# A change to a kernel

A Trainium2 kernel in Tile. Each change is traced through the code before it is run; then its result is given, and at the end why.

## The inputs

From the reference program:

~~~python
D_MODEL = 1024
BATCH = 1
SEQ = 1024
DEPTH = 1
RET_HEADS = 8
RET_DK = 64
RET_DV = 128
RET_CHUNK = 128
ROPE_BASE = 10000.0
SB_HEADS = 8
SB_DH = 64
SB_BLOCK = 128
PEER_HEADS = 8
N_KEYS = 128
N_EXPERTS = N_KEYS * N_KEYS
PEER_TOPK = 16
PEER_DKEY = 256
PEER_CHUNK = 128
EPS = 1e-6
RET_QK = RET_HEADS * RET_DK
RET_V = RET_HEADS * RET_DV
SB_W = SB_HEADS * SB_DH
IN_SIZES = (RET_QK, RET_QK, RET_V, RET_V, SB_W, SB_W, SB_W, D_MODEL, D_MODEL)
IN_WIDTH = sum(IN_SIZES)
kernel_name = 'hybrid_retention_stickbreak_peer'
_drawn_inputs = setup_inputs
def setup_inputs(seed: int = 0) -> dict:
    key = jax.random.key(seed)
    ks = jax.random.split(key, 17)
    f = jnp.float32
    nrm = lambda k, shape, s: jax.random.normal(k, shape, f) * s
    gain = lambda k, shape: 1.0 + 0.02 * jax.random.normal(k, shape, f)
    return {
        'x': jax.random.normal(ks[0], (BATCH, SEQ, D_MODEL), f),
        'norm_attn': gain(ks[1], (DEPTH, D_MODEL)),
        'w_in': nrm(ks[2], (DEPTH, D_MODEL, IN_WIDTH), D_MODEL ** -0.5),
        'ret_q_norm': gain(ks[3], (DEPTH, RET_DK)),
        'ret_k_norm': gain(ks[4], (DEPTH, RET_DK)),
        'ret_group_norm': gain(ks[5], (DEPTH, RET_V)),
        'sb_q_norm': gain(ks[6], (DEPTH, SB_DH)),
        'sb_k_norm': gain(ks[7], (DEPTH, SB_DH)),
        'w_branch_ret': nrm(ks[8], (DEPTH, RET_V, D_MODEL), RET_V ** -0.5),
        'w_branch_sb': nrm(ks[9], (DEPTH, SB_W, D_MODEL), SB_W ** -0.5),
        'w_out': nrm(ks[10], (DEPTH, D_MODEL, D_MODEL), D_MODEL ** -0.5),
        'norm_ffn': gain(ks[11], (DEPTH, D_MODEL)),
        'peer_w_q': nrm(ks[12], (DEPTH, D_MODEL, PEER_HEADS * PEER_DKEY), D_MODEL ** -0.5),
        'peer_sub_keys_1': nrm(ks[13], (DEPTH, N_KEYS, PEER_DKEY // 2), (PEER_DKEY // 2) ** -0.5),
        'peer_sub_keys_2': nrm(ks[14], (DEPTH, N_KEYS, PEER_DKEY // 2), (PEER_DKEY // 2) ** -0.5),
        'peer_u': nrm(ks[15], (DEPTH, N_EXPERTS, D_MODEL), D_MODEL ** -0.5),
        'peer_v': nrm(ks[16], (DEPTH, N_EXPERTS, D_MODEL), PEER_HEADS ** -0.5),
    }
def setup_inputs(seed=0):
    import zlib
    import numpy as np
    out = dict(_drawn_inputs(seed))
    spreads = {}
    factors = {'ret_q_norm': 3.516,
     'ret_k_norm': 11.625,
     'ret_group_norm': 10.359,
     'sb_q_norm': 22.538,
     'sb_k_norm': 25.818,
     'norm_ffn': 9.863}
    for name, (base, spread) in spreads.items():
        noise = np.random.default_rng([zlib.crc32(name.encode()), seed]).standard_normal(out[name].shape)
        drawn = base * np.exp(spread * noise) if base else spread * noise
        out[name] = __import__('jax').numpy.asarray(drawn.astype(out[name].dtype))
    for name, factor in factors.items():
        out[name] = (out[name] * factor).astype(out[name].dtype)
    return out
~~~

## The kernel

This version passes the check below. Parts that the changes do not touch are left out, as marked.

~~~python
import math
from contextlib import ExitStack
import concourse.bass as bass
import concourse.tile as tile
from concourse import mybir
from concourse._compat import with_exitstack
F32 = mybir.dt.float32
F32R = mybir.dt.float32r
BF16 = mybir.dt.bfloat16
I32 = mybir.dt.int32
U32 = mybir.dt.uint32
AF = mybir.ActivationFunctionType
OP = mybir.AluOpType
AX = mybir.AxisListType
PSUM = bass.MemoryType.PSUM
DRAM = bass.MemoryType.DRAM
D = 1024
S = 1024
P = 128
KT = D // P
NB = S // P
H = 8
NKEY = 128
TOPK = 16
EPS = 1e-6
NCAND = [TOPK // (a + 1) for a in range(TOPK)]
OFFC = [sum(NCAND[:a]) for a in range(TOPK)]
NC_ALL = sum(NCAND)
PAIRS = [(a, a + 1, NCAND[a]) for a in range(8)] + [(8, 16, 1)]
C_RQ, C_RK, C_RV, C_RG, C_SQ, C_SK, C_SV, C_GA, C_GB = 0, 512, 1024, 2048, 3072, 3584, 4096, 4608, 5632
GROUPS = [(0, 3), (3, 6), (6, 8)]
N_GATHER = 3
def hpos(h):
    u = (h % 2) * 4 + h // 2
    return slice(u * P, (u + 1) * P)
PACE = [5.5, 3.3]
@with_exitstack
def layer(ctx: ExitStack, tc: tile.TileContext, a: dict, out: bass.AP, dbg=None, stop=None):
    nc = tc.nc
    V, A, G, T, DQ = nc.vector, nc.scalar, nc.gpsimd, nc.tensor, nc.sync
    dram = ctx.enter_context(tc.tile_pool(name="dram", bufs=1, space=DRAM))
    const = ctx.enter_context(tc.tile_pool(name="const", bufs=1))
    gat = ctx.enter_context(tc.tile_pool(name="gat", bufs=1))
    small = ctx.enter_context(tc.tile_pool(name="small", bufs=2))
    def load_const(pool, name, shape, dt=F32):
        t = pool.tile(shape, dt, name="c_" + name)
        DQ.dma_start(t, a[name])
        return t
    def row_bcast(pool, name, n):
        t = pool.tile([P, n], F32, name="b_" + name)
        DQ.dma_start(t, bass.AP(tensor=a[name].tensor, offset=a[name].offset, ap=[[0, P], [1, n]]))
        return t
    ident = load_const(const, "ident", [P, P])
    iota = load_const(const, "iota", [P, P])
    def per_block(name, shape):
        return [dram.tile(shape, F32, name=f"{name}{b}") for b in range(NB)]
# ... lines 57 to 60 left out
    ND = (NB - N_GATHER) * P
    d_hT = [[dram.tile([P, ND], F32, name=f"d_hT{u}_{k}") for k in range(KT)] for u in range(2)]
    d_G = dram.tile([P, P, ND], F32, name="d_G")
    ready = []
    g_idx = [gat.tile([P, P], I32, name=f"g_idx{b}") for b in range(N_GATHER)]
    g_gate = [gat.tile([P, P], F32, name=f"g_gate{b}") for b in range(N_GATHER)]
    SETS = {AF.Exp: "natural_log_exp_and_others", AF.Ln: "natural_log_exp_and_others",
# ... lines 68 to 71 left out
    def act(out, in_, func, **kw):
        s = SETS.get(func)
        if s is not None and s != table["set"]:
            load = A.preload_act_table_set(s)
            for n in table["since"]:
                tc.add_manual_dep(load.ins, n, order, reason="table")
            table.update(set=s, load=load.ins.name, since=[])
        i = A.activation(out=out, in_=in_, func=func, **kw)
        if s is not None:
            tc.add_manual_dep(i.ins, table["load"], order, reason="table")
            table["since"].append(i.ins.name)
        return i
    def rstd_of(ss, n, inv):
        m = small.tile([P, n], F32, name="rs_m")
        y = small.tile([P, n], F32, name="rs_y")
        t = small.tile([P, n], F32, name="rs_t")
        V.tensor_scalar(m, ss, inv, EPS, op0=OP.mult, op1=OP.add)
        act(out=t, in_=m, func=AF.Ln)
        act(out=y, in_=t, func=AF.Exp, scale=-0.5)
        for _ in range(2):
            V.tensor_tensor(t, y, y, op=OP.mult)
            V.tensor_tensor(t, t, m, op=OP.mult)
            V.tensor_scalar(t, t, -0.5, 1.5, op0=OP.mult, op1=OP.add)
            V.tensor_tensor(y, y, t, op=OP.mult)
        return y
    def mm3(o, l, r, start, stop):
        T.matmul(o, l[0], r[0], start=start, stop=False)
        T.matmul(o, l[0], r[1], start=False, stop=False)
        T.matmul(o, l[1], r[0], start=False, stop=stop)
    def mixed(*streams):
        had = [0.0] * len(streams)
        live = set(range(len(streams)))
        while live:
            i = min(live, key=lambda j: (had[j], j))
            try:
                c = next(streams[i])
            except StopIteration:
                live.discard(i)
                continue
            had[i] += c
            yield c
    def main():
        es = ExitStack()
        cb = es.enter_context(tc.tile_pool(name="cbase", bufs=1))
        hp = es.enter_context(tc.tile_pool(name="heap", bufs=1))
        ps = es.enter_context(tc.tile_pool(name="ps", bufs=1, space=PSUM))
        NW, NB12, NT4 = 2, 7, 8
        def b12(shape, dt=F32, name="b12"):
            return hp.tile(shape, dt, name=name, tag="b12", bufs=NB12)
        def t4(shape, dt=F32, name="t4"):
            return hp.tile(shape, dt, name=name, tag="t4", bufs=NT4)
        def bank(tag="mm"):
            return ps.tile([P, 512], F32, name=tag, tag=tag, bufs={"mm": 2, "b": 3, "z": 2, "c": 1}[tag])
        s_gt = load_const(cb, "s_gt", [P, P])
        s_neg = load_const(cb, "s_neg", [P, P])
        dmask = load_const(cb, "dmask", [P, H, P])
        qdec = load_const(cb, "qdec", [P, 4, P])
# ... lines 129 to 131 left out
        g_grp = load_const(cb, "ret_group_norm", [P, H])
# ... lines 133 to 137 left out
        state = cb.tile([P, 4, P], F32, name="state")
        V.tensor_scalar(g_sq, g_sq, 0.125, None, op0=OP.mult)
        V.tensor_scalar(gk, gk, 0.125, None, op0=OP.mult)
        def split_w(src, kt):
            hi = hp.tile([P, kt, 256], F32R, name="wh", bufs=NW)
            lo = hp.tile([P, kt, 256], F32R, name="wl", bufs=NW)
            sv = src.rearrange("(k p) n -> p k n", p=P)
            for k0 in range(0, kt, 2):
                raw = hp.tile([P, 2, 256], F32, name="wraw", bufs=3)
                DQ.dma_start(raw, sv[:, k0:k0 + 2])
                A.copy(hi[:, k0:k0 + 2], raw)
                V.tensor_sub(lo[:, k0:k0 + 2], raw, hi[:, k0:k0 + 2])
            return hi, lo
        def rms(rows, gain=None):
            nb = len(rows)
            ss = small.tile([P, nb], F32, name="n_ss")
            for i, x in enumerate(rows):
                sq = hp.tile([P, D], BF16, name="n_sq", tag="k2", bufs=2)
                act(out=sq, in_=x, func=AF.Square, accum_out=ss[:, i:i + 1])
            r = rstd_of(ss, nb, 1.0 / D)
            for i, x in enumerate(rows):
                if gain is None:
                    V.tensor_scalar(x, x, r[:, i:i + 1], None, op0=OP.mult)
                else:
                    V.scalar_tensor_tensor(x, x, r[:, i:i + 1], gain, op0=OP.mult, op1=OP.mult)
        def split_T(xs, gain, dst):
            n = len(xs) * P
            for k in range(KT):
# ... lines 166 to 171 left out
                else:
                    act(out=dst[0][:, k], in_=p[:, :n], func=AF.Copy, scale=gain[:, k:k + 1])
                    V.scalar_tensor_tensor(dst[1][:, k], p[:, :n], gain[:, k:k + 1], dst[0][:, k],
                                           op0=OP.mult, op1=OP.subtract)
        def rows_w(src, i, w):
            p = bank()
            c = slice(i * P, (i + 1) * P)
            for u in range(2):
                for k in range(KT):
                    mm3(p[:, u * 256:(u + 1) * 256], (src[0][:, k, c], src[1][:, k, c]),
                        (w[u][0][:, k], w[u][1][:, k]), k == 0, k == KT - 1)
            return p
        def cols_w(w, u, src, kt, p, n):
            c = slice(u * P, (u + 1) * P)
            for k in range(kt):
                mm3(p[:, :n], (w[0][:, k, c], w[1][:, k, c]), (src[0][:, k], src[1][:, k]), k == 0, k == kt - 1)
            return p
        def group(b0, b1):
# ... lines 190 to 201 left out
            def win2(col):
                return [split_w(a["w_in"][:, col + c:col + c + 256], KT) for c in (0, 256)]
            def qk(col, dst, gain=None):
# ... lines 205 to 211 left out
                ss = small.tile([P, nb * 8], F32, name="qk_ss")
# ... lines 213 to 216 left out
                if gain is None:
                    for i in range(nb):
                        DQ.dma_start(dst[b0 + i], rr[:, i])
                    return
                tab = t4([P, 4, nb, 64], name="rope")
                for u, n in enumerate(("cos", "sin")):
                    DQ.dma_start(tab[:, u], a[n][b0 * P:b1 * P].rearrange("(b p) d -> p b d", p=P))
                gb = gain.unsqueeze(1)
                V.tensor_tensor(tab[:, 2], tab[:, 0], gb.to_broadcast([P, nb, 64]), op=OP.mult)
                for lo, hi in ((0, 32), (32, 0)):
                    V.tensor_tensor(tab[:, 3, :, lo:lo + 32], tab[:, 1, :, lo:lo + 32],
                                    gb[:, :, hi:hi + 32].to_broadcast([P, nb, 32]), op=OP.mult)
                o = b12([P, nb, 8, 64], name="qk_o")
                for i in range(nb):
                    cs, sn = (tab[:, 2 + u, i].unsqueeze(1).to_broadcast([P, 8, 64]) for u in range(2))
                    V.tensor_tensor(o[:, i], raw[:, i], cs, op=OP.mult)
                    G.tensor_tensor(sq[:, i, :, 0:32], raw[:, i, :, 32:64], sn[:, :, 0:32], op=OP.mult)
                    G.tensor_tensor(sq[:, i, :, 32:64], raw[:, i, :, 0:32], sn[:, :, 32:64], op=OP.mult)
                    V.tensor_tensor(o[:, i], o[:, i], sq[:, i], op=OP.add)
                    DQ.dma_start(dst[b0 + i], o[:, i].rearrange("p h d -> p (h d)"))
            def vv(col, dst, c):
                w = win2(col)
                raw = b12([P, nb, 512], name="vv")
                for i in range(nb):
                    A.copy(raw[:, i], rows_w(xnT, i, w))
                    DQ.dma_start(dst[b0 + i][:, c:c + 512], raw[:, i])
            for f in ((qk, C_SQ, d_sq), (qk, C_SK, d_sk), (vv, C_SV, d_sv, 0)):
                f[0](*f[1:])
                yield 5.2 * nb
            sbT = b12([P, 2, 4, nt], F32R, name="sbT")
            y_n = None
            def stick():
                nk = b1
                for pr in range(4):
                    pc = slice(pr * P, (pr + 1) * P)
                    vp = t4([P, nk, P], name="vp")
                    for b in range(nk):
                        DQ.dma_start(vp[:, b], d_sv[b][:, pc])
                    kS = b12([P, 2, nk * P], F32R, name="kS")
                    qS = b12([P, 2, 2, nt], F32R, name="qS")
                    for hh in range(2):
                        hc = slice(pr * P + hh * 64, pr * P + hh * 64 + 64)
                        for src, nn, f0, isk in ((d_sk, nk, 0, True), (d_sq, nb, b0, False)):
                            for i0 in range(0, nn, 4):
                                n = min(4, nn - i0)
                                dup = hp.tile([P, 4, 2, 64], F32, name="dup", tag="k2", bufs=2)
                                for i in range(n):
                                    for r in range(2):
                                        DQ.dma_start(dup[:, i, r], src[f0 + i0 + i][:, hc])
                                p = bank("b")
                                for i in range(n):
# ... lines 268 to 279 left out
                    for i in range(nb):
# ... lines 281 to 285 left out
                        for hh in range(2):
                            zs = t4([P, D], name="zs")
                            l = t4([P, D], name="sl")
                            for c in range(0, wd, 512):
                                e = min(wd, c + 512)
                                z = bank("z")
                                T.matmul(z[:, :e - c], qS[:, 0, hh, ts], kS[:, hh, c:e], start=True, stop=False)
                                T.matmul(z[:, :e - c], qS[:, 1, hh, ts], kS[:, hh, c:e], start=False, stop=True)
                                A.copy(zs[:, c:e], z[:, :e - c])
                            zz, ll = zs[:, :wd], l[:, :wd]
                            act(out=ll, in_=zz, func=AF.Abs)
                            act(out=ll, in_=ll, func=AF.Exp, scale=-1.0)
                            act(out=ll, in_=ll, func=AF.Ln, bias=1.0)
                            V.scalar_tensor_tensor(ll, zz, 0.0, ll, op0=OP.max, op1=OP.add)
                            G.tensor_tensor(l[:, dg], l[:, dg], s_gt, op=OP.mult)
                            V.tensor_tensor_scan(ll[:, ::-1], ll[:, ::-1], ll[:, ::-1], 0.0, op0=OP.add, op1=OP.bypass)
                            V.tensor_tensor(ll, zz, ll, op=OP.subtract)
                            G.tensor_tensor(l[:, dg], l[:, dg], s_neg, op=OP.add)
                            act(out=ll, in_=ll, func=AF.Exp)
                            w = zs.rearrange("p (j t) -> p j t", t=P)
                            for j0 in range(0, b + 1, 4):
                                n = min(4, b + 1 - j0)
                                p = bank("b")
                                for j in range(n):
                                    T.transpose(p[:, j * P:(j + 1) * P], l[:, (j0 + j) * P:(j0 + j + 1) * P], ident)
                                A.copy(w[:, j0:j0 + n], p[:, :n * P].rearrange("p (j t) -> p j t", t=P))
                            wT.append(w)
                        o = bank("c")[:, :P]
# ... lines 314 to 317 left out
                        A.copy(sbT[:, 0, pr, ts], o)
                        V.tensor_tensor(sbT[:, 1, pr, ts], o, sbT[:, 0, pr, ts], op=OP.subtract)
                        yield 2.0 + 0.3 * (b + 1)
            def other():
                nonlocal y_n
                for f in ((qk, C_RQ, d_rq, gq), (qk, C_RK, d_rk, gk), (vv, C_RV, d_rv, 0),
                          (vv, C_RV + 512, d_rv, 512)):
                    f[0](*f[1:])
                    yield 5.2 * nb
                y_n = b12([P, nb, D], name="y_n")
                for i in range(nb):
                    b = b0 + i
                    rqk = t4([P, 2, 512], name="rqk")
                    rv = t4([P, D], name="rv")
                    DQ.dma_start(rqk[:, 0], d_rq[b])
                    DQ.dma_start(rqk[:, 1], d_rk[b])
                    DQ.dma_start(rv, d_rv[b])
                    rkd = hp.tile([P, H, 64], F32, name="rkd", tag="k2", bufs=2)
                    G.tensor_tensor(rkd, rqk[:, 1].rearrange("p (h d) -> p h d", d=64),
                                    kdec.unsqueeze(2).to_broadcast([P, H, 64]), op=OP.mult)
                    tq = b12([P, 3, 4, P], name="tq")
                    rqT, rkT, qdT = tq[:, 0], tq[:, 1], tq[:, 2]
                    for u, dst in ((0, rqT), (1, rkT)):
                        p = bank("b")
                        for r in range(4):
                            T.transpose(p[:, r * P:(r + 1) * P], rqk[:, u, r * P:(r + 1) * P], ident)
                        pv = p.rearrange("p (r t) -> p r t", t=P)
                        A.copy(dst, pv)
                        if b and not u:
                            V.tensor_tensor(qdT, pv, qdec, op=OP.mult)
                    mv = small.tile([P, H, 2], F32, name="mv")
                    sT = t4([P, H, P], name="sT")
# ... lines 350 to 357 left out
                    for e in range(2):
# ... lines 359 to 361 left out
                        for u in range(4):
                            h = 2 * u + e
                            yo = y[:, u * P:(u + 1) * P]
                            T.matmul(yo, sT[:, 4 * e + u], rv[:, h * P:(h + 1) * P], start=True, stop=not b)
                            if b:
                                T.matmul(yo, qdT[r, u], state[r, u], start=False, stop=True)
                            st = small.tile([P, 6], F32, name="bst", bufs=4)
                            V.bn_stats(st, yo)
                            V.bn_aggr(mv[:, h], st)
                    var = small.tile([P, H], F32, name="var")
                    V.tensor_copy(var, mv[:, :, 1])
                    rs = rstd_of(var, H, 1.0)
                    for h in range(H):
                        V.tensor_scalar(y_n[:, i, h * P:(h + 1) * P], ys[h % 2][:, (h // 2) * P:(h // 2 + 1) * P],
                                        mv[:, h, 0:1], rs[:, h:h + 1], op0=OP.subtract, op1=OP.mult)
                    if b < NB - 1:
                        kv = bank("c")
                        for h in range(H):
                            r = slice(64 * (h % 2), 64 * (h % 2) + 64)
                            T.matmul(kv[r, (h // 2) * P:(h // 2 + 1) * P], rkd[:, h], rv[:, h * P:(h + 1) * P],
                                     start=True, stop=True)
                        for r in range(4):
                            kvr = kv[:, r * P:(r + 1) * P]
                            if b == 0:
                                V.tensor_copy(state[:, r], kvr)
                            else:
                                V.scalar_tensor_tensor(state[:, r], state[:, r], cdec[:, r:r + 1], kvr,
                                                       op0=OP.mult, op1=OP.add)
                    yield 8.0
            yield from mixed(stick(), other())
            retT = hl("retT")
            for h in range(H):
                if h % 2 == 0:
                    w = split_w(a["w_in"][:, C_RG + h * P:C_RG + h * P + 256], KT)
                p = cols_w(w, h % 2, xnT, KT, bank(), nt)
                sl = t4([P, nt], name="silu")
                act(out=sl, in_=p[:, :nt], func=AF.Silu)
                pt = bank("b")
                for i in range(nb):
                    T.transpose(pt[:, i * P:(i + 1) * P], y_n[:, i, h * P:(h + 1) * P], ident)
                V.scalar_tensor_tensor(sl, pt[:, :nt], g_grp[:, h:h + 1], sl, op0=OP.mult, op1=OP.mult)
                A.copy(retT[0][:, h], sl)
                G.tensor_tensor(retT[1][:, h], sl, retT[0][:, h], op=OP.subtract)
                yield 1.35 * nb
            mixT = hl("mixT")
            for br in range(2):
                wsrc, src, kt, gcol = ((a["w_branch_ret"], retT, 8, C_GA),
                                       (a["w_branch_sb"], (sbT[:, 0], sbT[:, 1]), 4, C_GB))[br]
                for d in range(KT):
                    if d % 2 == 0:
                        wg = split_w(a["w_in"][:, gcol + d * P:gcol + d * P + 256], KT)
                        w = split_w(wsrc[:, d * P:d * P + 256], kt)
                    pg = cols_w(wg, d % 2, xnT, KT, bank(), nt)
                    sg = t4([P, nt], name="sig")
                    act(out=sg, in_=pg[:, :nt], func=AF.Sigmoid)
                    pb = cols_w(w, d % 2, src, kt, bank("z"), nt)
                    m0, m1 = (m[:, d] for m in mixT)
                    V.tensor_tensor(sg, sg, pb[:, :nt], op=OP.mult)
                    if br:
                        V.tensor_tensor(sg, sg, m0.bitcast(F32), op=OP.add)
                        V.tensor_tensor(sg, sg, m1.bitcast(F32), op=OP.add)
                    A.copy(m0, sg)
                    G.tensor_tensor(m1, sg, m0, op=OP.subtract)
                    yield 1.95 * nb if br else 2.6 * nb
            xs = []
            for i in range(nb):
                t = t4([P, D], name="x_in2")
                DQ.dma_start(t, a["x"][(b0 + i) * P:(b0 + i + 1) * P])
                xs.append(t)
            for c in range(0, D, 512):
                w = [split_w(a["w_out"][:, c + u:c + u + 256], KT) for u in (0, 256)]
                for i in range(nb):
                    V.tensor_tensor(xs[i][:, c:c + 512], xs[i][:, c:c + 512], rows_w(mixT, i, w), op=OP.add)
# ... lines 435 to 455 left out
            for q in range(2 * H):
                if q % 2 == 0:
                    w = split_w(a["peer_w_q"][:, q * P:q * P + 256], KT)
                qT = hp.tile([P, nt], F32, name="qT", bufs=2)
# ... lines 460 to 463 left out
                for i in range(nb):
# ... lines 465 to 467 left out
                    rest = small.tile([P, NKEY], F32, name="rest")
# ... lines 469 to 474 left out
            def tail():
                indf = t4([P, nb, 2, H, TOPK], name="indf")
                V.tensor_copy(indf.rearrange("p b u h k -> p (b u h k)"), ind.rearrange("p b u h k -> p (b u h k)"))
                for i in range(nb):
# ... lines 479 to 493 left out
                    ts = small.tile([P, H, TOPK], F32, name="ts", bufs=1)
                    pos = small.tile([P, H, TOPK], U32, name="pos", bufs=1)
                    for h in range(H):
                        rest = small.tile([P, NC_ALL], F32, name="rest2")
# ... lines 498 to 502 left out
                    gt = small.tile([P, H, TOPK], F32, name="gt", bufs=1)
                    sm = small.tile([P, H], F32, name="sm")
                    V.tensor_tensor(gt, ts, ts[:, :, 0:1].to_broadcast([P, H, TOPK]), op=OP.subtract)
                    act(out=gt, in_=gt, func=AF.Exp)
                    V.tensor_reduce(sm, gt, axis=AX.X, op=OP.add)
                    V.reciprocal(sm, sm)
                    gg = g_gate[b] if b < N_GATHER else gt.rearrange("p h k -> p (h k)")
                    V.tensor_tensor(gg.rearrange("p (h k) -> p h k", k=TOPK), gt,
                                    sm.unsqueeze(2).to_broadcast([P, H, TOPK]), op=OP.mult)
                    posf = small.tile([P, H, TOPK], F32, name="posf", bufs=1)
                    V.tensor_copy(posf, pos)
                    idx = small.tile([P, H, TOPK], F32, name="idx", bufs=1)
                    for h0 in range(0, H, 3):
                        hn = min(3, H - h0)
                        hs = slice(h0, h0 + hn)
                        eq = b12([P, hn, TOPK, NC_ALL], name="eq")
                        V.tensor_tensor(eq, iota[:, 0:NC_ALL].unsqueeze(1).unsqueeze(1).to_broadcast([P, hn, TOPK, NC_ALL]),
                                        posf[:, hs].unsqueeze(3).to_broadcast([P, hn, TOPK, NC_ALL]), op=OP.is_equal)
                        G.tensor_tensor(eq, eq, ci[:, hs].unsqueeze(2).to_broadcast([P, hn, TOPK, NC_ALL]), op=OP.mult)
                        V.tensor_reduce(idx[:, hs], eq, axis=AX.X, op=OP.add)
                    if b < N_GATHER:
                        V.tensor_copy(g_idx[b], idx.rearrange("p h k -> p (h k)"))
                        ready.append(b)
                        yield 15.0
                        continue
                    ii = small.tile([P, 2, P], I32, name="ii", bufs=1)
                    V.tensor_copy(ii[:, 0], idx.rearrange("p h k -> p (h k)"))
                    V.tensor_single_scalar(ii[:, 1], ii[:, 0], NKEY - 1, op=OP.bitwise_and)
                    V.tensor_single_scalar(ii[:, 0], ii[:, 0], 7, op=OP.logical_shift_right)
                    jf = small.tile([P, 2, P], F32, name="jf", bufs=1)
                    V.tensor_copy(jf, ii)
                    p = bank("b")
                    T.transpose(p[:, 0:P], jf[:, 0], ident)
                    T.transpose(p[:, P:2 * P], jf[:, 1], ident)
                    T.transpose(p[:, 2 * P:3 * P], gg, ident)
                    sl = small.tile([P, 3, P], F32, name="sl3", bufs=1)
                    A.copy(sl, p[:, 0:3 * P].rearrange("p (u t) -> p u t", t=P))
                    DQ.dma_start(d_sel[b], sl)
                    yield 15.0
            tails.append(tail())
        def hot(b0, b1, tb, stage_of, bank_of, sel_of, o1_of, o2_of):
            for b in range(b0, b1):
                sel = sel_of()
                DQ.dma_start(sel, d_sel[b])
                for s0 in range(0, P, tb):
                    stage = stage_of()
                    for t0 in range(s0, s0 + tb, 8):
                        o2 = o2_of()
                        io = iota.unsqueeze(1).to_broadcast([P, 8, P])
                        V.tensor_tensor(o2, io, sel[:, 1, t0:t0 + 8].unsqueeze(2).to_broadcast([P, 8, P]),
                                        op=OP.is_equal)
                        for h0 in (0, 4):
                            p = bank_of()
                            o1 = o1_of()
                            for u in range(4):
                                t = t0 + h0 + u
                                V.tensor_scalar(o1[:, u], iota, sel[:, 0, t:t + 1], sel[:, 2, t:t + 1],
                                                op0=OP.is_equal, op1=OP.mult)
                                T.matmul(p[:, u * P:(u + 1) * P], o2[:, h0 + u], o1[:, u], start=True, stop=True)
                            A.copy(stage[:, :, t0 - s0 + h0:t0 - s0 + h0 + 4], p.rearrange("p (u i) -> p i u", i=P))
                        yield 2.4
                    at = (b - N_GATHER) * P + s0
                    DQ.dma_start(d_G[:, :, at:at + tb].rearrange("i j t -> j i t"), stage)
        def early_hot(b0, b1):
            return hot(max(b0, N_GATHER), b1, 16, lambda: b12([P, P, 16], name="stage"), lambda: bank("b"),
                       lambda: t4([P, 3, P], name="sel"),
                       lambda: hp.tile([P, 4, P], F32, name="o1", tag="k2", bufs=2),
                       lambda: t4([P, 8, P], name="o2"))
        tails = []
        for gi, (b0, b1) in enumerate(GROUPS):
            streams = [group(b0, b1)]
            if gi:
                def behind(k, t):
                    yield from t
                    if stop is None:
                        yield from early_hot(*GROUPS[k])
                streams.append(behind(gi - 1, tails.pop()))
            yield from mixed(*streams)
        if tails:
            yield from tails.pop()
        es.close()
        if stop in ("base", "route"):
            return
        with ExitStack() as g:
            kp = g.enter_context(tc.tile_pool(name="dk", bufs=1))
            nbd = NB - N_GATHER
            CH = 4
            TH = ND // 2 if ND > 512 else ND
            hT = [kp.tile([P, KT, ND], F32R, name=f"dhT{u}") for u in range(2)]
# ... lines 592 to 594 left out
            y = kp.tile([P, nbd, D], F32, name="y")
            for b in range(nbd):
                DQ.dma_start(y[:, b], d_x1[N_GATHER + b])
            with ExitStack() as g2:
                work = g2.enter_context(tc.tile_pool(name="ohw", bufs=2))
                stp = g2.enter_context(tc.tile_pool(name="ohs", bufs=2))
                ps = g2.enter_context(tc.tile_pool(name="ohp", bufs=4, space=PSUM))
                yield from hot(max(GROUPS[-1][0], N_GATHER), NB, 64, lambda: stp.tile([P, P, 64], F32, name="stage"),
                               lambda: ps.tile([P, 512], F32, name="oh"), lambda: stp.tile([P, 3, P], F32, name="sel"),
                               lambda: work.tile([P, 4, P], F32, name="o1"), lambda: work.tile([P, 8, P], F32, name="o2"))
            up = g.enter_context(tc.tile_pool(name="du", bufs=2))
            ps = g.enter_context(tc.tile_pool(name="dps", bufs=2, space=PSUM))
            yield "dense"
            def acts(c):
                ur = up.tile([P, KT, P], F32, name="ur")
                uh = up.tile([P, KT, P], F32R, name="uh")
                ul = up.tile([P, KT, P], F32R, name="ul")
                DQ.dma_start(ur, a["peer_uT"][c])
                A.copy(uh, ur)
                G.tensor_sub(ul, ur, uh)
                vr = up.tile([P, D], F32, name="vr")
                vh = up.tile([P, D], F32R, name="vh", bufs=CH + 1)
                vl = up.tile([P, D], F32R, name="vl", bufs=CH + 1)
                DQ.dma_start(vr, a["peer_v"][c * P:(c + 1) * P])
                A.copy(vh, vr)
                V.tensor_sub(vl, vr, vh)
                gg = up.tile([P, ND], F32, name="gg")
                DQ.dma_start(gg, d_G[c])
                ga = up.tile([P, ND], F32, name="ga", bufs=1)
                ah = up.tile([P, ND], F32R, name="ah", bufs=CH + 1)
                al = up.tile([P, ND], F32R, name="al", bufs=CH + 1)
                p = ps.tile([P, 1024], F32, name="h")
                for k in range(KT):
                    for j, t0 in enumerate(range(0, ND, TH)):
                        mm3(p[:, j * 512:j * 512 + TH], (uh[:, k], ul[:, k]),
                            (hT[0][:, k, t0:t0 + TH], hT[1][:, k, t0:t0 + TH]), k == 0, k == KT - 1)
                for j, t0 in enumerate(range(0, ND, TH)):
                    act(out=ga[:, t0:t0 + TH], in_=p[:, j * 512:j * 512 + TH], func=AF.Gelu_apprx_tanh)
                V.tensor_tensor(ga, ga, gg, op=OP.mult)
                A.copy(ah, ga)
                G.tensor_tensor(al, ga, ah, op=OP.subtract)
                return ah, al, vh, vl
            def outs(parts):
                for b in range(nbd):
                    bs = slice(b * P, (b + 1) * P)
                    for f in range(2):
                        p = ps.tile([P, 512], F32, name="yo", bufs=4)
                        ds = slice(f * 512, f * 512 + 512)
                        for u, (ah, al, vh, vl) in enumerate(parts):
                            mm3(p, (ah[:, bs], al[:, bs]), (vh[:, ds], vl[:, ds]), u == 0, u == len(parts) - 1)
                        V.tensor_tensor(y[:, b, ds], y[:, b, ds], p, op=OP.add)
# ... lines 646 to 658 left out
    def gather():
        def rows(tab, b, s):
            t = gat.tile([P, D], F32, name="row", bufs=4)
            G.indirect_dma_start(out=t, out_offset=None, in_=tab,
                                 in_offset=bass.IndirectOffsetOnAxis(ap=g_idx[b][:, s:s + 1], axis=0))
            return t
        for b in range(N_GATHER):
            x = gat.tile([P, D], F32, name="g_hn", tag="g_x")
            DQ.dma_start(x, d_hn[b])
            h = gat.tile([P, P], F32, name="g_h")
# ... lines 669 to 674 left out
            acc = gat.tile([P, D], F32, name="g_acc", tag="g_x")
# ... lines 676 to 743 left out
def kernel(**inputs):
# ... lines 745 to 749 left out
    for name, v in host_arrays(inputs).items():
        v = np.ascontiguousarray(v)
        arrays["in_" + name] = v
        aps[name] = nc.dram_tensor("in_" + name, v.shape, mybir.dt.from_np(v.dtype), kind="ExternalInput").ap()
    out = nc.dram_tensor("out_dram", (S, D), F32, kind="ExternalOutput").ap()
# ... lines 755 to 759 left out
~~~

## The check

Each version is built for the chip and then run in the instruction-level simulator with its race detector on. The run must end, and the outputs must be finite and agree with the reference within bounds. A version can fail by a data race, a semaphore race, a deadlock, NaN or inf, wrong values, a read of memory that it has not written, or a refusal by the build. The simulator fills memory that was never written with NaN and refuses most reads of bytes that still belong to an earlier tile. Tile gives a tile its slot at its first write; tiles of one tag take their slots in the order in which the code first writes them, while other ready work may be reordered; a deadlock over slots is found when the kernel is built.

## Change 1, to the kernel above

~~~diff
--- before.py
+++ after.py
@@ -33,6 +33,7 @@
 def hpos(h):
     u = (h % 2) * 4 + h // 2
     return slice(u * P, (u + 1) * P)
+TAIL = 28.0
 PACE = [5.5, 3.3]
 @with_exitstack
 def layer(ctx: ExitStack, tc: tile.TileContext, a: dict, out: bass.AP, dbg=None, stop=None):
@@ -102,9 +103,9 @@
         had = [0.0] * len(streams)
         live = set(range(len(streams)))
         while live:
-            i = min(live, key=lambda j: (had[j], j))
+            i = min(live, key=lambda j: (had[j] / streams[j][1], j))
             try:
-                c = next(streams[i])
+                c = next(streams[i][0])
             except StopIteration:
                 live.discard(i)
                 continue
@@ -115,7 +116,7 @@
         cb = es.enter_context(tc.tile_pool(name="cbase", bufs=1))
         hp = es.enter_context(tc.tile_pool(name="heap", bufs=1))
         ps = es.enter_context(tc.tile_pool(name="ps", bufs=1, space=PSUM))
-        NW, NB12, NT4 = 2, 7, 8
+        NW, NB12, NT4 = 2, 6, 11
         def b12(shape, dt=F32, name="b12"):
             return hp.tile(shape, dt, name=name, tag="b12", bufs=NB12)
         def t4(shape, dt=F32, name="t4"):
@@ -226,14 +227,13 @@
                 for lo, hi in ((0, 32), (32, 0)):
                     V.tensor_tensor(tab[:, 3, :, lo:lo + 32], tab[:, 1, :, lo:lo + 32],
                                     gb[:, :, hi:hi + 32].to_broadcast([P, nb, 32]), op=OP.mult)
-                o = b12([P, nb, 8, 64], name="qk_o")
                 for i in range(nb):
                     cs, sn = (tab[:, 2 + u, i].unsqueeze(1).to_broadcast([P, 8, 64]) for u in range(2))
-                    V.tensor_tensor(o[:, i], raw[:, i], cs, op=OP.mult)
                     G.tensor_tensor(sq[:, i, :, 0:32], raw[:, i, :, 32:64], sn[:, :, 0:32], op=OP.mult)
                     G.tensor_tensor(sq[:, i, :, 32:64], raw[:, i, :, 0:32], sn[:, :, 32:64], op=OP.mult)
-                    V.tensor_tensor(o[:, i], o[:, i], sq[:, i], op=OP.add)
-                    DQ.dma_start(dst[b0 + i], o[:, i].rearrange("p h d -> p (h d)"))
+                    V.tensor_tensor(raw[:, i], raw[:, i], cs, op=OP.mult)
+                    V.tensor_tensor(raw[:, i], raw[:, i], sq[:, i], op=OP.add)
+                    DQ.dma_start(dst[b0 + i], rr[:, i])
             def vv(col, dst, c):
                 w = win2(col)
                 raw = b12([P, nb, 512], name="vv")
@@ -297,10 +297,10 @@
                             act(out=ll, in_=ll, func=AF.Exp, scale=-1.0)
                             act(out=ll, in_=ll, func=AF.Ln, bias=1.0)
                             V.scalar_tensor_tensor(ll, zz, 0.0, ll, op0=OP.max, op1=OP.add)
-                            G.tensor_tensor(l[:, dg], l[:, dg], s_gt, op=OP.mult)
+                            V.tensor_tensor(l[:, dg], l[:, dg], s_gt, op=OP.mult)
                             V.tensor_tensor_scan(ll[:, ::-1], ll[:, ::-1], ll[:, ::-1], 0.0, op0=OP.add, op1=OP.bypass)
                             V.tensor_tensor(ll, zz, ll, op=OP.subtract)
-                            G.tensor_tensor(l[:, dg], l[:, dg], s_neg, op=OP.add)
+                            V.tensor_tensor(l[:, dg], l[:, dg], s_neg, op=OP.add)
                             act(out=ll, in_=ll, func=AF.Exp)
                             w = zs.rearrange("p (j t) -> p j t", t=P)
                             for j0 in range(0, b + 1, 4):
@@ -324,7 +324,7 @@
                           (vv, C_RV + 512, d_rv, 512)):
                     f[0](*f[1:])
                     yield 5.2 * nb
-                y_n = b12([P, nb, D], name="y_n")
+                y_n = []
                 for i in range(nb):
                     b = b0 + i
                     rqk = t4([P, 2, 512], name="rqk")
@@ -335,8 +335,9 @@
                     rkd = hp.tile([P, H, 64], F32, name="rkd", tag="k2", bufs=2)
                     G.tensor_tensor(rkd, rqk[:, 1].rearrange("p (h d) -> p h d", d=64),
                                     kdec.unsqueeze(2).to_broadcast([P, H, 64]), op=OP.mult)
-                    tq = b12([P, 3, 4, P], name="tq")
-                    rqT, rkT, qdT = tq[:, 0], tq[:, 1], tq[:, 2]
+                    tq = t4([P, 2, 4, P], name="tq")
+                    rqT, rkT = tq[:, 0], tq[:, 1]
+                    qdT = hp.tile([P, 4, P], F32, name="qdT", tag="k2", bufs=2)
                     for u, dst in ((0, rqT), (1, rkT)):
                         p = bank("b")
                         for r in range(4):
@@ -368,11 +369,12 @@
                             st = small.tile([P, 6], F32, name="bst", bufs=4)
                             V.bn_stats(st, yo)
                             V.bn_aggr(mv[:, h], st)
+                    y_n.append(t4([P, D], name="y_n"))
                     var = small.tile([P, H], F32, name="var")
                     V.tensor_copy(var, mv[:, :, 1])
                     rs = rstd_of(var, H, 1.0)
                     for h in range(H):
-                        V.tensor_scalar(y_n[:, i, h * P:(h + 1) * P], ys[h % 2][:, (h // 2) * P:(h // 2 + 1) * P],
+                        V.tensor_scalar(y_n[i][:, h * P:(h + 1) * P], ys[h % 2][:, (h // 2) * P:(h // 2 + 1) * P],
                                         mv[:, h, 0:1], rs[:, h:h + 1], op0=OP.subtract, op1=OP.mult)
                     if b < NB - 1:
                         kv = bank("c")
@@ -388,25 +390,9 @@
                                 V.scalar_tensor_tensor(state[:, r], state[:, r], cdec[:, r:r + 1], kvr,
                                                        op0=OP.mult, op1=OP.add)
                     yield 8.0
-            yield from mixed(stick(), other())
-            retT = hl("retT")
-            for h in range(H):
-                if h % 2 == 0:
-                    w = split_w(a["w_in"][:, C_RG + h * P:C_RG + h * P + 256], KT)
-                p = cols_w(w, h % 2, xnT, KT, bank(), nt)
-                sl = t4([P, nt], name="silu")
-                act(out=sl, in_=p[:, :nt], func=AF.Silu)
-                pt = bank("b")
-                for i in range(nb):
-                    T.transpose(pt[:, i * P:(i + 1) * P], y_n[:, i, h * P:(h + 1) * P], ident)
-                V.scalar_tensor_tensor(sl, pt[:, :nt], g_grp[:, h:h + 1], sl, op0=OP.mult, op1=OP.mult)
-                A.copy(retT[0][:, h], sl)
-                G.tensor_tensor(retT[1][:, h], sl, retT[0][:, h], op=OP.subtract)
-                yield 1.35 * nb
+            yield from mixed((stick(), 4 * (1 + nb * (2.3 + 0.3 * b1))), (other(), nb * (4 * 5.2 + 8)))
             mixT = hl("mixT")
-            for br in range(2):
-                wsrc, src, kt, gcol = ((a["w_branch_ret"], retT, 8, C_GA),
-                                       (a["w_branch_sb"], (sbT[:, 0], sbT[:, 1]), 4, C_GB))[br]
+            def branch(wsrc, src, kt, gcol, more):
                 for d in range(KT):
                     if d % 2 == 0:
                         wg = split_w(a["w_in"][:, gcol + d * P:gcol + d * P + 256], KT)
@@ -417,12 +403,28 @@
                     pb = cols_w(w, d % 2, src, kt, bank("z"), nt)
                     m0, m1 = (m[:, d] for m in mixT)
                     V.tensor_tensor(sg, sg, pb[:, :nt], op=OP.mult)
-                    if br:
+                    if more:
                         V.tensor_tensor(sg, sg, m0.bitcast(F32), op=OP.add)
                         V.tensor_tensor(sg, sg, m1.bitcast(F32), op=OP.add)
                     A.copy(m0, sg)
                     G.tensor_tensor(m1, sg, m0, op=OP.subtract)
-                    yield 1.95 * nb if br else 2.6 * nb
+                    yield 2.6 * nb if more else 1.95 * nb
+            yield from branch(a["w_branch_sb"], (sbT[:, 0], sbT[:, 1]), 4, C_GB, False)
+            retT = hl("retT")
+            for h in range(H):
+                if h % 2 == 0:
+                    w = split_w(a["w_in"][:, C_RG + h * P:C_RG + h * P + 256], KT)
+                p = cols_w(w, h % 2, xnT, KT, bank(), nt)
+                sl = t4([P, nt], name="silu")
+                act(out=sl, in_=p[:, :nt], func=AF.Silu)
+                pt = bank("b")
+                for i in range(nb):
+                    T.transpose(pt[:, i * P:(i + 1) * P], y_n[i][:, h * P:(h + 1) * P], ident)
+                V.scalar_tensor_tensor(sl, pt[:, :nt], g_grp[:, h:h + 1], sl, op0=OP.mult, op1=OP.mult)
+                A.copy(retT[0][:, h], sl)
+                G.tensor_tensor(retT[1][:, h], sl, retT[0][:, h], op=OP.subtract)
+                yield 1.35 * nb
+            yield from branch(a["w_branch_ret"], retT, 8, C_GA, True)
             xs = []
             for i in range(nb):
                 t = t4([P, D], name="x_in2")
@@ -512,18 +514,18 @@
                     posf = small.tile([P, H, TOPK], F32, name="posf", bufs=1)
                     V.tensor_copy(posf, pos)
                     idx = small.tile([P, H, TOPK], F32, name="idx", bufs=1)
-                    for h0 in range(0, H, 3):
-                        hn = min(3, H - h0)
-                        hs = slice(h0, h0 + hn)
-                        eq = b12([P, hn, TOPK, NC_ALL], name="eq")
-                        V.tensor_tensor(eq, iota[:, 0:NC_ALL].unsqueeze(1).unsqueeze(1).to_broadcast([P, hn, TOPK, NC_ALL]),
-                                        posf[:, hs].unsqueeze(3).to_broadcast([P, hn, TOPK, NC_ALL]), op=OP.is_equal)
-                        G.tensor_tensor(eq, eq, ci[:, hs].unsqueeze(2).to_broadcast([P, hn, TOPK, NC_ALL]), op=OP.mult)
-                        V.tensor_reduce(idx[:, hs], eq, axis=AX.X, op=OP.add)
+                    eq = small.tile([P, NC_ALL], F32, name="eq")
+                    yield 10.0
+                    for h in range(H):
+                        for k in range(TOPK):
+                            V.scalar_tensor_tensor(eq, iota[:, 0:NC_ALL], posf[:, h, k:k + 1], ci[:, h],
+                                                   op0=OP.is_equal, op1=OP.mult, accum_out=idx[:, h, k:k + 1])
+                        if h % 2:
+                            yield 4.0
                     if b < N_GATHER:
                         V.tensor_copy(g_idx[b], idx.rearrange("p h k -> p (h k)"))
                         ready.append(b)
-                        yield 15.0
+                        yield 2.0
                         continue
                     ii = small.tile([P, 2, P], I32, name="ii", bufs=1)
                     V.tensor_copy(ii[:, 0], idx.rearrange("p h k -> p (h k)"))
@@ -538,7 +540,7 @@
                     sl = small.tile([P, 3, P], F32, name="sl3", bufs=1)
                     A.copy(sl, p[:, 0:3 * P].rearrange("p (u t) -> p u t", t=P))
                     DQ.dma_start(d_sel[b], sl)
-                    yield 15.0
+                    yield 2.0
             tails.append(tail())
         def hot(b0, b1, tb, stage_of, bank_of, sel_of, o1_of, o2_of):
             for b in range(b0, b1):
@@ -548,9 +550,13 @@
                     stage = stage_of()
                     for t0 in range(s0, s0 + tb, 8):
                         o2 = o2_of()
-                        io = iota.unsqueeze(1).to_broadcast([P, 8, P])
-                        V.tensor_tensor(o2, io, sel[:, 1, t0:t0 + 8].unsqueeze(2).to_broadcast([P, 8, P]),
-                                        op=OP.is_equal)
+                        if t0 // 8 % 2:
+                            for u in range(8):
+                                act(out=o2[:, u], in_=iota, func=AF.Abs, scale=-1.0, bias=sel[:, 1, t0 + u:t0 + u + 1])
+                            act(out=o2, in_=o2, func=AF.Relu, scale=-1.0, bias=1.0)
+                        else:
+                            V.tensor_tensor(o2, iota.unsqueeze(1).to_broadcast([P, 8, P]),
+                                            sel[:, 1, t0:t0 + 8].unsqueeze(2).to_broadcast([P, 8, P]), op=OP.is_equal)
                         for h0 in (0, 4):
                             p = bank_of()
                             o1 = o1_of()
@@ -570,13 +576,14 @@
                        lambda: t4([P, 8, P], name="o2"))
         tails = []
         for gi, (b0, b1) in enumerate(GROUPS):
-            streams = [group(b0, b1)]
+            streams = [(group(b0, b1), 149.0 * (b1 - b0))]
             if gi:
-                def behind(k, t):
+                k0, k1 = GROUPS[gi - 1]
+                def behind(t):
                     yield from t
                     if stop is None:
-                        yield from early_hot(*GROUPS[k])
-                streams.append(behind(gi - 1, tails.pop()))
+                        yield from early_hot(k0, k1)
+                streams.append((behind(tails.pop()), TAIL * (k1 - k0) + 38.4 * max(0, k1 - max(k0, N_GATHER))))
             yield from mixed(*streams)
         if tails:
             yield from tails.pop()
@@ -605,6 +612,7 @@
             up = g.enter_context(tc.tile_pool(name="du", bufs=2))
             ps = g.enter_context(tc.tile_pool(name="dps", bufs=2, space=PSUM))
             yield "dense"
+            g.enter_context(tc.manual_schedule(engines={mybir.EngineType.Pool}))
             def acts(c):
                 ur = up.tile([P, KT, P], F32, name="ur")
                 uh = up.tile([P, KT, P], F32R, name="uh")
@@ -617,7 +625,7 @@
                 vl = up.tile([P, D], F32R, name="vl", bufs=CH + 1)
                 DQ.dma_start(vr, a["peer_v"][c * P:(c + 1) * P])
                 A.copy(vh, vr)
-                V.tensor_sub(vl, vr, vh)
+                G.tensor_sub(vl, vr, vh)
                 gg = up.tile([P, ND], F32, name="gg")
                 DQ.dma_start(gg, d_G[c])
                 ga = up.tile([P, ND], F32, name="ga", bufs=1)
~~~

### Trace

1. The hunks in order.
- `TAIL = 28.0` and `mixed`: streams become (generator, weight) pairs, so the trace order changes.
- `NW, NB12, NT4 = 2, 6, 11`: tag b12 goes from 7 to 6 slots, tag t4 from 8 to 11.
- `qk`: tile `qk_o` (b12) is gone; rope works in place in `raw`; the DMA reads `rr[:, i]`.
- `stick`: two mask operations move from GpSimd to VectorE.
- `other`: `y_n` becomes a list of t4 tiles; `tq` moves to t4; `qdT` is a new tile of tag k2 (bufs=2).
- After `mixed`: `mixT` and the sb branch come first, then `retT`, then the ret branch.
- `tail`: `eq` is one small tile, `idx` is written by `accum_out`, and new yields lie inside a block.
- `hot`: odd groups of 8 build `o2` on ScalarE.
- Group loop: weights, `k0, k1` in a closure.
- Dense phase: `manual_schedule` for Pool; `vl` moves to GpSimd.

2. Rope. Both GpSimd lines read `raw[:, i]` before `V.tensor_tensor(raw[:, i], raw[:, i], cs` overwrites it in program order, and Tile tracks that write after read. The sum is raw·cos + sq, as before. `rr` is defined in left-out lines 205 to 216; the gain-free path already stores it.

3. Tag k2, two slots of 2 KiB. Users: `n_sq`, `dup`, `rkd`, `o1` in `early_hot`, now `qdT` ([P,4,128] fp32, 2048 bytes, no growth). For b = 0 the line `if b and not u` never writes `qdT`, so it takes no slot, and `if b:` guards its read. For 1 ≤ b < NB - 1 `rkd` and `qdT` hold both slots until the `qdT[r, u]` and `rkd[:, h]` matmuls. The only printed yield in that body is `yield 8.0` at its end, so other streams meet both tiles with all readers already traced. Lines 350 to 361 are left out. Can `qdT` wait on a slot held by something later? The other slot belongs to an earlier `dup`, `o1`, `n_sq`, `rkd` or `qdT`. `o1` is written and read within one `h0` trip, before `yield 2.4`. No cycle shows.

4. Tag b12, six slots. `hl` is left out; the cut fits it if each call gives two b12 tiles. In the old order the peak was xnT 2, sbT 1, y_n 1, retT 2, then mixT 2 after y_n died, which is 7 and agrees with the old constant. In the new order: during the sb branch xnT 2, sbT 1, mixT 2 make 5. `sbT` dies at d = 7. Then retT 2 comes, so xnT 2, mixT 2, retT 2 make 6 of 6.

5. Is a seventh tile asked for while these six live? `early_hot` takes `b12([P, P, 16], name="stage")`, and a stage lives across a yield: tb = 16 gives two `t0` trips, each ending in `yield 2.4`, and the DMA to `d_G` comes after the second yield.
- Group 0 has no second stream.
- Group 1: `early_hot(0, 3)` runs `range(3, 3)`, empty; `eq` has left b12.
- Group 2 (nb = 2, weight 298): second stream weight 28·3 + 38.4·3 = 199.2. The tail gives 10 + 4·4 + 2 = 28 per block and hot gives 16·2.4 = 38.4 per block, so this weight is exact and the stream lasts until the group reaches fraction 1.

6. Where does group 2 stand when `retT` is written? Costs: first projections 3·10.4 = 31.2. `other` gives 4·10.4 + 16 = 57.6. `stick` gives 4·(4.1 + 4.4) = 34, plus about 4 to 6 of unseen yields by its weight 41.6. The sb branch gives 8·3.9 = 31.2. The sum is about 160 plus the left-out opening, fraction near 0.55. The retT loop adds 21.6 and the ret branch 41.6, so the six tiles live from about 0.55 to 0.76. The tail covers fraction 0 to 84/199.2 = 0.42 and hot covers 0.42 to 1. So `stage` tiles are first written in the middle of the six-tile window, many times: each stage spans 4.8/199.2 = 0.024, about fourteen stages.

7. Follow that. With six slots held by xnT, mixT and retT, a `stage` written in the ret branch needs a slot freed only when the branch ends (xnT and retT die at d = 7). Can the branch finish past the waiting stage? Its first write is `A.copy(stage[...], p...)`, with `p = bank("b")`, three slots. The blocked copy holds one b bank. The next `h0` trips take the other two and block too, since their stages come later in tag order or are the same tile. In the retT loop, `pt = bank("b")` comes after those in tag order and waits for a b bank. The retT loop spans 0.07, about three stages or twelve banks. So `pt` for a later h waits on the stage copy, the copy waits on a b12 slot, and the slot waits on the ret branch, which needs all of `retT`. Tag t4 closes the same loop: each `o2` waits for its matmuls, and `sg` follows them in tag order. This is a cycle if the count in step 4 is right.

8. Test of the count against the passing code. In the old group 2, the peak of 7 (xnT, sbT, retT, mixT) also overlapped with `eq` or `stage`. The old mix was by absolute cost: the second stream had 45 + 115.2 = 160.2, and the old `mixT` was first written near 130 + 21.6 plus the opening, about 160, where that stream ends. In the old retT loop the count was 6 plus one stage, 7. So the old constant fits the count only because hot ended in time. The new weights remove that and drop a slot. Could size differ? Slots are per tag and sized to the largest tile, so nb = 2 frees none. The placement of xnT and `hl` in b12 rests on left-out lines.

9. Space. A b12 slot is 8·384·4 = 12 KiB, three t4 slots are 12 KiB; the net is zero. `eq` adds 2·224 bytes (200 padded to a multiple of 32).

10. Tag t4. In group 1: `indf` and unseen tail tiles across the new yields, `vp`, three `y_n`, and `rqk`, `rv`, `tq`, `sT` make about 10 or 11 of 11. It is tight, and the unseen tiles decide it.

11. Values. `idx`: one match times `ci`, summed; the Trainium skill does not say how the reduce operation of this `accum_out` is chosen. `o2`: relu(1 − |sel − iota|) is exact on integers, and the Trainium skill, ScalarE: Activation LUTs, puts relu and abs in every table set. The branch swap only commutes a sum. `G.tensor_sub(vl, vr, vh)` is SBUF only, like `ul`. `manual_schedule` could be refused.

12. Weighing. The first fault expected is the slot cycle of step 7 among b12, bank b and `retT` in group 2, found at build. Below it rank a t4 shortage, also a deadlock, and a refusal of `accum_out` or `manual_schedule`. The forecast is a deadlock.

Verdict before the run: it deadlocks (chance of passing: 22 in 100).

### Result

The version deadlocked.

~~~text
DeadlockException: Deadlock detected!
Tile row_17786 (needed by I-17789, InstDMACopy from kernel.py::670) is waiting for a slot of tag 'row' (without tag= or offset=, a tile's tag is its name) of pool 'gat' (bufs=4); all of that tag's slots are held by row_17442, row_17531, row_17568, row_17666.
Tile g_hn_23972 (needed by I-23973, InstDMACopy from kernel.py::675) is waiting for a slot of tag 'g_x' of pool 'gat' (bufs=1); all of that tag's slots are held by g_acc_17440.
Tile stage_16567 (needed by I-16580, InstTensorCopy from kernel.py::568) is waiting for a slot of tag 'b12' of pool 'heap' (bufs=6); all of that tag's slots are held by mixT0_15776, mixT1_15777, retT0_16512, retT1_16513, xnT0_12416, xnT1_12417.
Tile b_16651 (needed by I-16654, InstMatmult from kernel.py::567) is waiting for a slot of tag 'b' (without tag= or offset=, a tile's tag is its name) of pool 'ps' (bufs=3); all of that tag's slots are held by b_16570, b_16581, b_16640.
Tile o1_16734 (needed by I-16735, InstTensorScalarPtr from kernel.py::565) is waiting for a slot of tag 'k2' of pool 'heap' (bufs=2); all of that tag's slots are held by o1_16652, o1_16723.
Tile o2_16907 (needed by I-16908, InstTensorTensor from kernel.py::558) is waiting for a slot of tag 't4' of pool 'heap' (bufs=11); all of that tag's slots are held by o2_16630, o2_16720, o2_16833, sel_15536, sel_16904, silu_16710, silu_16769, silu_16825, silu_16895, y_n_15357, y_n_15646.
Tile mm_17093 (needed by I-17094, InstMatmult from kernel.py::99) is waiting for a slot of tag 'mm' (without tag= or offset=, a tile's tag is its name) of pool 'ps' (bufs=2); all of that tag's slots are held by mm_16954, mm_17024.
Tile wh_17307 (needed by I-17311, InstTensorCopy from kernel.py::149) is waiting for a slot of tag 'wh' (without tag= or offset=, a tile's tag is its name) of pool 'heap' (bufs=2); all of that tag's slots are held by wh_17057, wh_17075.
[cut]
~~~

## Trying a fix

Step 7 found it: `stage_16567` (line 568) waits for a `b12` slot, all 6 held by two `mixT`, two `retT` and two `xnT`. `b_16651` (line 567) waits behind it. The repair must take `stage` out of `b12`. The message is cut.

~~~diff
--- before.py
+++ after.py
@@ -571,5 +571,5 @@
                     DQ.dma_start(d_G[:, :, at:at + tb].rearrange("i j t -> j i t"), stage)
         def early_hot(b0, b1):
-            return hot(max(b0, N_GATHER), b1, 16, lambda: b12([P, P, 16], name="stage"), lambda: bank("b"),
+            return hot(max(b0, N_GATHER), b1, 8, lambda: t4([P, P, 8], name="stage"), lambda: bank("b"),
                        lambda: t4([P, 3, P], name="sel"),
                        lambda: hp.tile([P, 4, P], F32, name="o1", tag="k2", bufs=2),
~~~

With `tb` at 8, `stage` is 128·8·4 = 4096 bytes, one `t4` slot, so no space is added and `early_hot` takes no `b12` slot. In group 2 `t4` holds two `y_n`, `sel` and `stage` across yields, four tiles, as three `y_n` and `indf` did in group 1, whose tiles precede the reported ones. Twice as many stores follow, each of half the size. `accum_out` and the Pool schedule remain unproven. Chance of passing: 73 in 100.

The patched version passed the check.

The run confirms the slot cycle and its cure; the patched version was not run on a chip. It gives up store size: `early_hot` writes `d_G` in twice as many, half-sized pieces. The run passes `accum_out` and the Pool schedule without testing either alone. "must take `stage` out of `b12`" is too strong: a seventh slot would also break this cycle. "four tiles" omits `vp`, live across the yields of `stick`. The `t4` count also rests on left-out lines, so it is the passing run, not the count, that shows eleven slots to be enough.

## Why change 1 failed

The deciding rule comes from the check above: a tile takes its slot at its first write, and tiles of one tag are first written in the order in which the code writes them. A tile beyond the slots of its tag waits for a release, and the build deadlocks where that release needs the waiting tile, directly or through another tag. Here the release of a `b12` slot needs the ret branch, which needs `pt`, and `pt` comes behind the `b` banks held by the copies into the waiting `stage`.

The passing kernel had the same `stage` line, but seven `b12` slots and mixing by absolute cost, which likely ended `early_hot` near the first write of `mixT` (not run).

On a chip. The build stops while the instructions are being ordered, so no program exists and nothing reaches a chip.

The trace in hindsight. Steps 4, 5 and 7 decided it. The message settles the guess that `hl` and xnT give two b12 tiles each.

Step 6 is off: "about fourteen stages" does not fit its window of 0.21; 0.21/0.024 is about nine. Its "about 4 to 6" of unseen yields rests on left-out lines; the weight exceeds the printed 34 by 7.6. Its fractions depend on the cost of the left-out opening, so they were guesses. Step 8 says that the old peak of 7 "also overlapped with `eq` or `stage`", but its own count ends that stream about where `mixT` is first written.

Step 3, "No cycle shows": k2 is listed as blocked, but its holders are `o1` tiles, not `qdT`.

Step 10 rested on unseen tiles. In the message t4 fills partly with `o2` and `silu` tiles that come after the waiting `stage`, and the patched version passes with `NT4` at 11 and `stage` in that tag. The doubts of step 11 about `accum_out` and `manual_schedule` name no fault in the message, and the patched version keeps both and passes.

To carry over. When a change cuts a tag's slot count or alters how streams are interleaved, count the long-lived tiles of that tag at their peak and check every tile that the other stream first writes inside that window, then follow every tag, in SBUF or PSUM, whose slots stay held while it waits, and see whether the release it waits for needs one of them.
